# A change to a kernel

A Trainium2 kernel in raw Bass. Each change is traced through the code before it is run; then its result is given, and at the end why.

## The inputs

From the reference program:

~~~python
D_MODEL = 1024
BATCH = 1
SEQ = 1024
DEPTH = 2
GRID_W = 64
CTX_LEN = 256
N_EVEN = (DEPTH + 1) // 2
N_ODD = DEPTH // 2
EPS = 1e-6
CONV_W = 3
GLA_HEADS = 4
GLA_DK = 64
GLA_DV = 128
GLA_RANK = 16
GLA_TAU = 16.0
GLA_CHUNK = 64
GLA_QK = GLA_HEADS * GLA_DK
GLA_V = GLA_HEADS * GLA_DV
HY_WIDTH = 512
HY_EMB = 33
HY_BANDS = (HY_EMB - 1) // 2
HY_HIDDEN = 64
HY_FAST_DECAY = 0.3
HY_SLOW_DECAY = 1.5
HY_TARGET = 1e-2
EV_SPLIT = (GLA_QK, 2 * GLA_QK, 2 * GLA_QK + GLA_V, 2 * GLA_QK + 2 * GLA_V,
            2 * GLA_QK + 2 * GLA_V + GLA_RANK, 2 * GLA_QK + 2 * GLA_V + 2 * GLA_RANK)
EV_IN = 2 * GLA_QK + 2 * GLA_V + 2 * GLA_RANK + 3 * HY_WIDTH
EV_MIX = GLA_V + HY_WIDTH
SC_WIDTH = D_MODEL
N_GROUPS = 4
EXP_PER_GROUP = 8
N_EXPERTS = N_GROUPS * EXP_PER_GROUP
TOP_K = 2
D_EXPERT = 512
MOE_BLOCK = 128
kernel_name = 'hybrid_gla_hyena_shortconv_hmoe_dit'
~~~

The reference program's inputs, by name, type and shape:

~~~text
x: float32 [1, 1024, 1024]
c: float32 [1, 1024]
ctx: float32 [1, 256, 1024]
c_ctx: float32 [1024]
mod_w: float32 [2, 1024, 6144]
mod_b: float32 [2, 6144]
norm_mix: float32 [2, 1024]
norm_ffn: float32 [2, 1024]
norm_final: float32 [1024]
ev_w_in: float32 [1, 1024, 3104]
ev_w_out: float32 [1, 1024, 1024]
gla_wa_f: float32 [1, 16, 256]
gla_ba_f: float32 [1, 256]
gla_wa_b: float32 [1, 16, 256]
gla_ba_b: float32 [1, 256]
gla_norm: float32 [1, 128]
hy_conv_w: float32 [1, 3, 1536]
hy_conv_b: float32 [1, 1536]
hy_w1: float32 [1, 33, 64]
hy_b1: float32 [1, 64]
hy_f1: float32 [1, 64]
hy_w2: float32 [1, 64, 64]
hy_b2: float32 [1, 64]
hy_f2: float32 [1, 64]
hy_w3: float32 [1, 64, 1024]
hy_skip: float32 [1, 512]
od_w_in: float32 [1, 1024, 3072]
od_conv_w: float32 [1, 3, 1024]
od_w_out: float32 [1, 1024, 1024]
rt_w_grp: float32 [2, 1024, 4]
rt_b_grp: float32 [2, 4]
rt_w_exp: float32 [2, 1024, 32]
rt_b_exp: float32 [2, 32]
ex_w1: float32 [2, 32, 1024, 512]
ex_w3: float32 [2, 32, 1024, 512]
ex_w2: float32 [2, 32, 512, 1024]
~~~

## The kernel

This version passes the check below. Parts that the changes do not touch are left out, as marked.

~~~python
from contextlib import ExitStack
import concourse.bass as bass
import numpy as np
from concourse import mybir
F32 = mybir.dt.float32
I32 = mybir.dt.int32
ALU = mybir.AluOpType
ACT = mybir.ActivationFunctionType
AX = mybir.AxisListType
P = 128
D = 1024
SEQ = 1024
CTX = 256
DEPTH = 2
EPS = 1e-6
KC = D // P
TT = SEQ // P
CT = CTX // P
TOK = SEQ + CTX
HEADS, DK, DV, RANK = 4, 64, 128, 16
TAU = 16.0
CH = 64
NCH = SEQ // CH
# ... lines 24 to 28 left out
NG, EPG, NE, FE = 4, 8, 32, 512
# ... lines 30 to 32 left out
ASSIGN = 2 * SEQ
NJ = SEQ // P
CAP = 96
NP = NE * CAP // P
# ... lines 37 to 48 left out
K_ID, K_UT, K_IOTA, K_E64, K_J, K_TV, K_ONE, K_MASK, K_END = 0, 128, 256, 384, 416, 424, 432, 560, 816
def constants():
    cst = np.zeros((P, K_END), np.float32)
    p, c = np.arange(P)[:, None], np.arange(P)[None, :]
    cst[:, K_ID:K_ID + P] = p == c
    cst[:, K_UT:K_UT + P] = p < c
    cst[:, K_IOTA:K_IOTA + P] = c
    cst[:, K_E64:K_E64 + NE] = 64 - np.arange(NE)
    cst[:, K_J:K_J + NJ] = np.arange(NJ)
    cst[:, K_TV:K_TV + TT] = 2 * (np.arange(TT)[None, :] * P + p)
    cst[:, K_ONE:K_ONE + P] = 1.0
    same = (p // CH) == (c // CH)
    mask = np.stack([same & (p <= c), same & (p >= c)], 1).astype(np.int32)
    cst[:, K_MASK:K_END] = mask.reshape(P, 2 * P).view(np.float32)
    t = np.linspace(0.0, 1.0, SEQ, dtype=np.float32)
    pos = np.arange(SEQ, dtype=np.float32)
    nb = (EMB - 1) // 2
    bands = np.linspace(1e-4, nb - 1, nb, dtype=np.float32)
    ang = np.float32(2.0 * np.pi / SEQ) * pos[:, None] * bands[None]
# ... lines 68 to 73 left out
    w = np.pi * (2 * k[None, :] + 1) * np.arange(SEQ)[:, None] / 2048.0
    cs = np.stack([np.cos(w), np.sin(w)])
    fwd = cs.reshape(2, 2, P, 2, 2, KT, P).transpose(2, 5, 0, 4, 3, 1, 6)
    inv = (cs / 1024.0).reshape(2, SEQ // 4, 4, KT, P)[:, :, :, 0::2].transpose(4, 3, 0, 2, 1)
    return {
        "cst": cst, "zT": np.ascontiguousarray(z.T), "win": win,
# ... lines 80 to 82 left out
def build(nc, a, out):
    with ExitStack() as ctx:
# ... lines 85 to 89 left out
        cst = sb("constants", [P, K_END])
# ... lines 91 to 94 left out
        mod = sb("mod", [P, DEPTH, 6, KC])
        mod_ctx = sb("mod_ctx", [P, 2, KC])
        gain_x = sb("gain_x", [P, 2 * DEPTH + 1, KC])
# ... lines 98 to 110 left out
        def at(off, *dims):
            n = int(np.prod(dims))
            v = arena[:, off:off + n]
            if len(dims) == 2:
                return v.rearrange("p (a b) -> p a b", a=dims[0])
            if len(dims) == 3:
                return v.rearrange("p (a b c) -> p a b c", a=dims[0], b=dims[1])
            if len(dims) == 4:
                return v.rearrange("p (a b c d) -> p a b c d", a=dims[0], b=dims[1], c=dims[2])
            return v
        ps = ctx.enter_context(nc.psum_tensor("ps", [P, 8, 512], F32))
        def bank(b):
            return ps[:, b, :]
        ident = cst[:, K_ID:K_ID + P]
# ... lines 125 to 127 left out
        U = at(12288, KC, SEQ)
        UC = at(20480, KC, CTX)
        MIX = at(22528, KC, SEQ)
        HEAD_V = at(26624, TT + CT, GV)
        Q, K, KD = at(31744, SEQ), at(32768, TOK), at(34048, SEQ)
# ... lines 133 to 137 left out
        QP, KP = [at(43520, SEQ), at(1280, SEQ)], [at(44544, TOK), at(0, TOK)]
        HYP = [at(n, KC, P) for n in (2304, 21504, 40960)]
        X0C = at(4096, HC, SEQ)
        STAGE = [[X0C[:, 3], at(11264, SEQ)], [X0C[:, 3], at(11264, SEQ)],
                 [at(43520, SEQ), at(44544, SEQ)], [at(0, SEQ), at(1024, SEQ)]]
# ... lines 143 to 151 left out
        VX = at(8192, HC, SEQ)
        VTM = at(34816, 2, KT, HW)
        X1C = at(20480, SEQ)
        DFT = at(12288, KT, 2, 2, 4 * P)
        YF = at(12288, KT, 4, HW)
        IDFT = at(38912, 2, 2, SEQ)
# ... lines 158 to 162 left out
        PTMP = [at(20480, 2, HW), at(47104, 2, HW)]
# ... lines 164 to 172 left out
        ZT, ARG, TURNS, HH1 = at(47104, SEQ), at(46080, SEQ), at(45056, SEQ), at(44032, SEQ)
        HH2_EARLY, HH2, W3H = at(47104, SEQ), at(40960, SEQ), at(21504, SEQ)
# ... lines 175 to 177 left out
        H = at(38912, TT, D)
        GTM = at(20480, KC, SEQ)
        UQ = [[at(12288, KC, SEQ)[:, 4 * k:4 * k + 4, n * 512:(n + 1) * 512] for n in range(2)] for k in range(2)]
# ... lines 181 to 183 left out
        CGT = at(36864, 2, SEQ)
# ... lines 185 to 188 left out
        XG = at(24576, 2, D)
        XT = at(26624, 2, KC * P)
        YS = at(28672, 2, D)
        XN, VTT, SQ_OUT = at(12288, 2, D), at(14336, 2, KC * P), at(16384, 2, D)
# ... lines 193 to 198 left out
        OVER = at(33632, 2, NP - 1)
# ... lines 200 to 206 left out
        HOT0, RHS0 = at(18432, 2, TT, P), at(34592, 2, TT, NP)
# ... lines 208 to 211 left out
        SLOT_ROW = at(36272, NJ * NE).bitcast(I32)
        SLOT_TOK = at(36528, NJ * NE).bitcast(I32)
        ACTIVE_F = at(36784, NJ, NE)
        ACTIVE = at(37040, NJ * NE).bitcast(I32)
# ... lines 216 to 221 stand in the diff
        CY = at(24576, NCY, 2, D)
        GF = at(34816, D)
# ... lines 224 to 229 stand in the diff
        s_cin = sem("s_cin")
        s_x = sem("s_x")
        slab_full = [sem(f"slab_full{n}") for n in range(RING)]
# ... lines 233 to 322 left out
        hot_ready = sem("hot_ready")
        tab_mm = sem("tab_mm")
# ... lines 325 to 328 left out
        x_full = [sem(f"x_full{b}") for b in range(2)]
        x_T = sem("x_T")
        xt_ready = sem("xt_ready")
# ... lines 332 to 348 left out
        ov_xt = sem("ov_xt")
# ... lines 350 to 415 left out
        def halves_before(l, p):
            return 3 * NP * l + max(3 * p - 1, 0)
# ... lines 418 to 421 left out
        def _(sp):
# ... lines 423 to 436 left out
            def rows_in():
                sp.dma_start(cst[:], a["cst"]).then_inc(s_cin, 16)
                sp.dma_start(c_raw[:, 0], a["c"].rearrange("o (p j) -> p (o j)", j=KC)).then_inc(s_cin, 16)
                sp.dma_start(c_raw[:, 1], a["c_ctx"].rearrange("(p j) -> p j", j=KC)).then_inc(s_cin, 16)
            def moe_weights(l):
                srcs = [a["ex_w1"], a["ex_w3"], a["ex_w2"]]
                n0 = l * NP
                def weights(e, m, halves=(0, 1)):
                    for half in halves:
# ... lines 446 to 461 left out
                weights(0, 0)
                weights(1, 0)
# ... lines 464 to 470 stand in the diff
                weights(1, 2)
                for p in range(NP):
                    freed = [e + 2 for e in range(NE - 2) if last_pass(e) == p]
                    freed_down = [e + 2 for e in range(NE - 2) if last_pass(e) == p - 1]
                    if freed:
                        for m, mm in ((0, up_mm), (1, gate_mm)):
# ... lines 477 to 479 left out
                            sp.wait_ge(mm, n0 + p + 1)
                            for e in freed:
                                weights(e, m, (1,))
                    if freed_down:
# ... lines 484 to 486 left out
                        sp.wait_ge(y_mm, n0 + p)
                        for e in freed_down:
                            weights(e, 2, (1,))
            def moe_overflow(l):
                flag = sp.value_load(ANY[0:1, 0:1])
                with sp.If(flag > 0):
                    with sp.Fori(0, NJ) as t:
                        with sp.Fori(0, NE) as e:
                            n = t * NE + e
                            act_flag = sp.value_load(ACTIVE[0:1, bass.ds(n, 1)])
# ... lines 497 to 512 left out
            def combine(l):
                for b in range(2):
                    sp.wait_ge(y_out[b], 16 * (NP // 2) * (l + 1))
# ... lines 516 to 564 left out
            sp.dma_start(H, a["x"][0].rearrange("(i p) d -> p i d", p=P)).then_inc(tables_in, 16)
            for l in range(DEPTH):
# ... lines 567 to 582 left out
                sp.wait_ge(y_mm, NP * (l + 1))
# ... lines 584 to 586 left out
            for i in range(TT):
                sp.wait_ge(o_ready, i + 1)
                sp.dma_start(out[0, i * P:(i + 1) * P, :], H[:, i, :]).then_inc(s_out, 16)
            sp.wait_ge(s_out, 16 * TT)
        @block.gpsimd
        def _(pool):
# ... lines 593 to 630 left out
            def gates_out():
                pool.wait_ge(m_ready, NSEC)
                for l in range(DEPTH):
                    for g in range(2):
                        pool.dma_start(gate_rows[2 * l + g].rearrange("(p j) -> p j", j=KC), mod[:, l, 3 * g + 2])\
# ... lines 636 to 656 left out
            for t in range(2 * KT):
                pool.wait_ge(dif_ready, t + 1)
                nc.gpsimd.tensor_tensor(HDIF[:, t], HDIF[:, t], WIN[:, t], ALU.mult).then_inc(filt_win, 1)
# ... lines 660 to 670 stand in the diff
                if l or p >= 2:
                    pool.wait_ge(y_out[b], (l * NP + p - b) // 2 * 16)
                pool.indirect_dma_start(
                    rows_y, bass.IndirectOffsetOnAxis(ap=PASS_ROW[:, p:p + 1], axis=0), YS[:, b], None,
                    bounds_check=ASSIGN - 1, oob_is_err=False).then_inc(y_out[b], 16)
            def experts(l):
                for i in range(TT):
                    pool.wait_ge(xn_ready, norm_base[2 * l + 1] + i + 1)
                    pool.dma_start(rows_hn[i * P:(i + 1) * P], XN[:, i % 2]).then_inc(hn_out[i % 2], 16)
# ... lines 680 to 684 left out
                for p in range(NP):
                    if p + 4 < NP:
                        gather(l, p + 4)
                    scatter(l, p)
                for b in range(2):
                    pool.wait_ge(y_out[b], (NP // 2) * (l + 1) * 16)
            def overflow(l):
                pool.wait_ge(tab_ready, l + 1)
                flag = pool.value_load(ANY[0:1, 0:1])
                with pool.If(flag > 0):
                    pool.wait_ge(ov_tab, l + 1)
                    with pool.Fori(0, NOV) as n:
                        nc.gpsimd.tensor_copy(IDX_G[:, 2:3], SLOT_TOK[:, bass.ds(n, 1)]).then_inc(ov_idx, 1)
                        nc.gpsimd.tensor_copy(IDX_S[:, 2:3], SLOT_ROW[:, bass.ds(n, 1)]).then_inc(ov_idx, 1)
                        pool.wait_ge(ov_idx, (n + (l * NOV + 1)) * 2)
                        pool.sem_inc(waited, 1)
                        pool.indirect_dma_start(
                            XG[:, 0], None, rows_hn,
                            bass.IndirectOffsetOnAxis(ap=IDX_G[:, 2:3], axis=0),
                            bounds_check=SEQ - 1, oob_is_err=False).then_inc(ov_x[l], 16)
                        pool.wait_ge(ov_y, n + (l * NOV + 1))
                        pool.sem_inc(waited, 1)
                        pool.indirect_dma_start(
                            rows_y, bass.IndirectOffsetOnAxis(ap=IDX_S[:, 2:3], axis=0), YS[:, 0], None,
                            bounds_check=ASSIGN - 1, oob_is_err=False).then_inc(ov_out[l], 16)
# ... lines 710 to 725 left out
        def _(act):
# ... lines 727 to 741 left out
            def columns(n, target, tiles):
                l = n // 2
                for i in tiles:
                    act.wait_ge(xn_T, norm_base[n] + i + 1)
                    if i < TT:
                        g, b = gain_x[:, n], mod[:, l, 0]
                    else:
                        g, b = gain_x[:, 2 * DEPTH], mod_ctx[:, 0]
                    for j in range(KC // 2, KC):
                        ins = nc.scalar.activation(
                            target(i, j), bank(4 * (i % 2) + 1)[:, (j - 4) * P:(j - 3) * P], ACT.Identity,
# ... lines 753 to 773 left out
            def keep_gates(first, last):
                act.wait_ge(m_used, 2 * NSEC)
                for n in range(first, last):
# ... lines 777 to 792 left out
            def gla_head(h):
# ... lines 794 to 813 left out
                nc.scalar.activation(KD, BB[:, 0:SEQ], ACT.Exp, scale=-1.0 / TAU).then_inc(eb_ready, 1)
                act.wait_ge(er_ready, 3 * (h + 1))
                act.wait_ge(eb_ready, 2 * h + 1)
                nc.scalar.activation(BB[:, 0:SEQ], BB[:, 0:SEQ], ACT.Exp, scale=1.0 / TAU).then_inc(eb_ready, 1)
# ... lines 818 to 892 left out
            def squares(n, i):
# ... lines 894 to 896 left out
                nc.scalar.activation(at(32768, 2, D)[:, i % 2], H[:, i], ACT.Square, accum_out=ss[:, i:i + 1])\
# ... lines 898 to 901 left out
            def normed_rows_and_columns():
                def columns_of(i):
                    act.wait_ge(xn_T, norm_base[2] + i + 1)
                    for j in range(KC):
                        ins = nc.scalar.activation(
                            U[:, j, i * P:(i + 1) * P], bank(TURN_BANKS[i % 2][j // 4])[:, (j % 4) * P:(j % 4 + 1) * P],
                            ACT.Identity, scale=gain_x[:, 2, j:j + 1], bias=mod[:, 1, 0, j:j + 1])
# ... lines 909 to 917 left out
            def od_products():
                act.wait_ge(od_mm, 1)
                nc.scalar.activation(CGT[:, 0, 0:512], bank(0), ACT.Copy).then_inc(od_kept, 1)
                for g in range(1, 3 * NQ):
# ... lines 922 to 924 left out
                    for p, n, done in ((2, 0, 1), (1, 3, 2), (0, 2, 4)):
                        act.wait_ge(od_mm, od_before(g) + done)
# ... lines 927 to 931 left out
            def mix_and_route(l):
                n = 2 * l + 1
                nb, sb_ = norm_base[n], scale_base[n]
                def square(i):
# ... lines 936 to 938 left out
                    nc.scalar.activation(SQ_OUT[:, i % 2], H[:, i], ACT.Square, accum_out=ss[:, i:i + 1])\
# ... lines 940 to 942 left out
                    nc.scalar.activation(rstd[:, i:i + 1], rstd[:, i:i + 1], ACT.Sqrt).then_inc(root_ready, 1)
                def scaled(i):
# ... lines 945 to 952 stand in the diff
                    if i >= 2:
                        act.wait_ge(lg_mm, l * TT + i - 1)
# ... lines 955 to 963 left out
                act.wait_ge(gexp_in, 2 * l + 1)
                nc.scalar.activation(LGD, LGD, ACT.Exp).then_inc(gexp_out, 1)
# ... lines 966 to 975 stand in the diff
                    act.wait_ge(up_mm, l * NP + p + 1)
                    nc.scalar.activation(SL, bank(2), ACT.Silu).then_inc(sl_ready, 1)
                    act.wait_ge(h_T, l * NP + p + 1)
                    nc.scalar.activation(HT, bank(4), ACT.Copy).then_inc(ht_ready, 1)
            def overflow(l):
                flag = act.value_load(ANY[0:1, 0:1])
                with act.If(flag > 0):
                    with act.Fori(0, NOV) as n:
                        act_flag = act.value_load(ACTIVE[0:1, bass.ds(n, 1)])
# ... lines 985 to 1013 left out
        def _(pe):
            def slab_in(n):
                pe.wait_ge(slab_full[n % RING], 16 * slab_loads(n))
            def spare(n, b):
                for _ in range(n):
                    nc.tensor.matmul(bank(b)[:, 0:256], ident, cst[:, 0:256], start=True, stop=True)
# ... lines 1020 to 1025 left out
            def modulation():
# ... lines 1027 to 1029 left out
                nc.tensor.transpose(bank(4)[:, 0:N_ROWS], small_rows[:], ident[0:N_ROWS, 0:N_ROWS])\
                    .then_inc(rows_T, 1)
                for j in range(KC):
                    ins = nc.tensor.transpose(bank(0)[:, j * N_VEC:(j + 1) * N_VEC], VEC[:, j::KC],
                                              ident[0:N_VEC, 0:N_VEC])
                ins.then_inc(rows_T, 1)
                pe.wait_ge(silu_ready, 2)
                for n in range(NMOD):
# ... lines 1038 to 1046 left out
                    if n < NMOD - 1:
                        spare(4, 7)
# ... lines 1049 to 1051 left out
                    if n == 2:
                        fold(0)
                        spare(3, 7)
                fold(1)
            def late_columns(g):
# ... lines 1057 to 1059 left out
                for j in range(KC):
                    ins = nc.tensor.matmul(bank(7)[:, g * KC + j:g * KC + j + 1], ACC[:, g % 2, j * P:(j + 1) * P],
                                           cst[:, K_ONE:K_ONE + 1], start=True, stop=True)
                ins.then_inc(m_cols, 1)
            def transposes(n, i, xn):
# ... lines 1065 to 1068 left out
                for j in range(KC):
                    ins = nc.tensor.transpose(bank(4 * (i % 2) + j // 4)[:, (j % 4) * P:(j % 4 + 1) * P],
                                              xn[:, i % 2, j * P:(j + 1) * P], ident)
# ... lines 1072 to 1168 left out
            def gla_head(h):
# ... lines 1170 to 1176 left out
                for q in range(3):
                    for i in range(4 * q, min(4 * q + 4, TT + CT)):
                        ins = nc.tensor.transpose(bank(2 + q)[:, (i % 4) * P:(i % 4 + 1) * P],
                                                  T1[:, i * P:(i + 1) * P], ident)
# ... lines 1181 to 1203 left out
                for g in range(2):
# ... lines 1205 to 1211 left out
                    for i in range(4 * g, 4 * g + 4):
                        for c in range(2):
                            t0 = (2 * i + c) * CH
                            ins = nc.tensor.matmul(tile(4 + g, i)[c * CH:(c + 1) * CH], Q[:, t0:t0 + CH], ST[:, 2 * i + c],
# ... lines 1216 to 1225 left out
                for half in range(2):
                    for i in range(4 * half, 4 * half + 4):
                        ins = nc.tensor.transpose(bank(half)[:, (i % 4) * P:(i % 4 + 1) * P], OT[:, i], ident)
                    ins.then_inc(o_T, 1)
            def hyena_transposes(c):
# ... lines 1231 to 1240 left out
                for par in range(2):
                    for tc in range(KT):
                        ins = nc.tensor.transpose(bank(b + par)[:, tc * P:(tc + 1) * P],
                                                  VX[:, c, times(par, tc)], ident)
# ... lines 1245 to 1312 left out
            def mix_and_route(l, first, mixed):
                n = 2 * l + 1
                nb, t0 = norm_base[n], TT * l
                ones = cst[:, K_ONE:K_ONE + P]
# ... lines 1317 to 1329 left out
                def turn_rows(i):
# ... lines 1331 to 1337 left out
                    for j in range(KC):
                        ins = nc.tensor.transpose(bank(4 + j // 4)[:, (j % 4) * P:(j % 4 + 1) * P],
                                                  H[:, i, j::KC], ident)
                    ins.then_inc(xn_T, 1)
                def logits(i):
# ... lines 1343 to 1346 left out
                    else:
                        pe.wait_ge(placed, t0 + i)
# ... lines 1349 to 1353 left out
                def places(i):
                    pe.wait_ge(oh_ready, t0 + i + 1)
                    ins = nc.tensor.matmul(bank(6)[:, 64:64 + NE], cst[:, K_UT:K_UT + P], SUMOH[:, i * NE:(i + 1) * NE],
                                           start=True, stop=i == 0)
                    if i:
                        before = SUMOH[:, 0:NE] if i == 1 else RUN[:, i - 1]
# ... lines 1360 to 1366 stand in the diff
                    if i == TT - 1:
                        ins.then_inc(tab_mm, 1)
                for i in range(TT):
# ... lines 1370 to 1379 left out
                spare(2, 2)
                turn_rows(TT - 1)
                spare(4, 2)
                logits(TT - 1)
                table_of_rows(TT - 2)
                spare(12, 2)
                places(TT - 1)
# ... lines 1387 to 1392 stand in the diff
            def overflow_tables(l):
                for n in range(2 * TT):
                    pe.wait_ge(ov_hot, 2 * TT * l + n + 1)
# ... lines 1396 to 1402 left out
            def hidden_columns():
                for j in range(FC):
                    ins = nc.tensor.transpose(bank(4)[:, j * P:(j + 1) * P], HS[:, j * P:(j + 1) * P], ident)
                return ins
            def down(w, half):
                for j in range(FC):
                    ins = nc.tensor.matmul(bank(5 + half), HT[:, j * P:(j + 1) * P],
                                           w[:, j, half * 512:(half + 1) * 512],
                                           start=j == 0, stop=j == FC - 1)
# ... lines 1412 to 1425 stand in the diff
                def pass_up(p, m):
                    x = XT[:, p % 2].rearrange("p (j t) -> p j t", j=KC)
# ... lines 1428 to 1433 left out
                            ins.then_inc(half_mm, 1)
                    return ins
# ... lines 1436 to 1443 stand in the diff
                    hidden_columns().then_inc(h_T, 1)
                def pass_down(p):
                    pe.wait_ge(ht_ready, n0 + p + 1)
                    weights_in(p, 2)
                    if n0 + p:
                        pe.wait_ge(y_ready, 2 * (n0 + p))
                    for j in range(FC):
# ... lines 1451 to 1453 left out
                                                       w_slot(e % 2, 2, FC, D)[:, j, half * 512:(half + 1) * 512],
                                                       start=j == 0, stop=j == FC - 1)
# ... lines 1456 to 1462 stand in the diff
                    pass_ups(p)
                    if p:
# ... lines 1465 to 1468 left out
                spare(12, 0)
                pass_down(NP - 1)
            def overflow(l):
                flag = pe.value_load(ANY[0:1, 0:1])
                with pe.If(flag > 0):
                    overflow_tables(l)
                    with pe.Fori(0, NOV) as n:
                        act_flag = pe.value_load(ACTIVE[0:1, bass.ds(n, 1)])
# ... lines 1477 to 1484 stand in the diff
                                pe.wait_ge(ov_w[m], (n + (l * NOV + 1)) * 16)
                                up(2 + m, w_slot(0, m, KC, FE), XT[:, 0].rearrange("p (j t) -> p j t", j=KC))\
# ... lines 1487 to 1506 left out
            def shortconv():
                pe.wait_ge(ov_left, 5)
                def turn_rows(i):
# ... lines 1510 to 1513 left out
                    for j in range(KC):
                        ins = nc.tensor.transpose(bank(TURN_BANKS[i % 2][j // 4])[:, (j % 4) * P:(j % 4 + 1) * P],
                                                  XN2[:, i % 2, j * P:(j + 1) * P], ident)
# ... lines 1517 to 1547 left out
                spare(14, 0)
                for i in range(5):
                    turn_rows(i)
                    if i < 4:
                        spare(4, 0)
# ... lines 1553 to 1570 left out
                spare(11, 3)
# ... lines 1572 to 1579 left out
        def _(dve):
# ... lines 1581 to 1587 left out
            def link(ins):
                step(ins)
                settle()
# ... lines 1591 to 1615 left out
            def rows_to_columns():
                link(V.tensor_reduce(FOLD, ident.rearrange("p (g r) -> p r g", g=4)[:, 0:2], AX.X, ALU.add))
# ... lines 1618 to 1622 left out
            def modulation():
# ... lines 1624 to 1629 left out
                for s in range(2):
                    for r, dst in ((0, mod[:, 0, s]), (1, mod_ctx[:, s])):
# ... lines 1632 to 1634 left out
                gain(0, mod[:, 0, 1], V_NMIX)
# ... lines 1636 to 1638 left out
            def gain(n, scale, v):
                step(V.scalar_tensor_tensor(out=gain_x[:, n], in0=scale, scalar=1.0, in1=vec_cols[:, :, v],
# ... lines 1641 to 1653 left out
            def late_modulation():
                def columns_in(g):
                    l, s = SECTIONS[g]
                    dve.wait_ge(m_cols, g + 1)
                    V.tensor_tensor(mod[:, l, s], bank(7)[:, g * KC:(g + 1) * KC], vec_cols[:, :, 6 * l + s], ALU.add)\
# ... lines 1659 to 1687 left out
                for l in range(DEPTH):
                    if l:
                        gain(2 * l, mod[:, l, 1], V_NMIX + l)
                    gain(2 * l + 1, mod[:, l, 4], V_NFFN + l)
                settle()
            dve.wait_ge(s_cin, 48)
            for k in range(2):
                step(V.tensor_scalar(row_number[:, k], cst[:, K_TV:K_TV + TT], float(k) - FAR, None, ALU.add))
            rows_to_columns()
            norm(0, X0, at(41984, 2, D),
                 lambda i, j: U[:, j, i * P:(i + 1) * P] if i < TT else UC[:, j, (i - TT) * P:(i - TT + 1) * P],
                 lambda i, j: gain_x[:, 0 if i < TT else 2 * DEPTH, j:j + 1],
                 lambda i, j: mod[:, 0, 0, j:j + 1] if i < TT else mod_ctx[:, 0, j:j + 1], modulation)
# ... lines 1701 to 1713 left out
            def gla_head(h):
# ... lines 1715 to 1732 left out
                V.tensor_tensor(KD, K[:, 0:SEQ], KD, ALU.mult).then_inc(kr_ready, 1)
                dve.wait_ge(eb_ready, 2 * h + 2)
                dve.wait_ge(dup_act, 2 * (h + 1))
                V.tensor_tensor(Q, Q, BB[:, 0:SEQ], ALU.mult).then_inc(kr_ready, 1)
# ... lines 1737 to 1747 left out
                last = [0, 0]
                for n in range(NCC + NCH - 1):
                    for d, r in ((0, fw), (1, bw)):
# ... lines 1751 to 1753 left out
                        if n == 0:
                            last[d] = step(V.tensor_copy(dst, ds(c, r)))
                            continue
                        src = (SCTX if n < NCC else ST[:, c])[r]
                        settle(last[d])
                        last[d] = step(V.scalar_tensor_tensor(out=dst, in0=src, scalar=decay[r, c:c + 1],
# ... lines 1760 to 1763 left out
                for g in range(2):
                    dve.wait_ge(a_mm, 2 * h + g + 1)
                    mask = cst[:, K_MASK:K_END].bitcast(I32).rearrange("p (a b) -> p a b", a=2)
# ... lines 1767 to 1785 left out
            def conv(dst, src, w0, bias):
# ... lines 1787 to 1790 left out
                link(V.scalar_tensor_tensor(out=dst[:, 1:], in0=src[:, 0:SEQ - 1], scalar=w0(0), in1=dst[:, 1:],
                                            op0=ALU.mult, op1=ALU.add))
                return V.scalar_tensor_tensor(out=dst[:, 0:SEQ - 1], in0=src[:, 1:], scalar=w0(2),
                                              in1=dst[:, 0:SEQ - 1], op0=ALU.mult, op1=ALU.add)
# ... lines 1795 to 1837 left out
            for g in range(2):
                for q in (0, 2, 4, 6):
                    even, odd = USUM[g][q], USUM[g][q + 1]
                    held = UHELD[q] if g else even
                    done = 16 + 8 * g + q
# ... lines 1843 to 1845 left out
                    else:
                        dve.wait_ge(butterfly, done + 1)
# ... lines 1848 to 1850 left out
            for kt in range(KT):
# ... lines 1852 to 1861 left out
                for row, second, op in ((0, 0, ALU.subtract), (2, 2, ALU.add)):
                    t0, t1 = (PTMP[row // 2][:, q] for q in range(2))
                    step(V.tensor_tensor(y[:, row + 1], u[0], w[:, second], ALU.mult))
                    step(V.tensor_tensor(y[:, row], u[2], w[:, 2 - second], ALU.mult))
                    n = step(V.tensor_tensor(t0, u[1], w[:, second + 1], ALU.mult))
# ... lines 1867 to 1870 left out
                    link(V.tensor_tensor(t0, t0, t1, op))
                    step(V.tensor_tensor(y[:, row], y[:, row + 1], t0, ALU.add))
                    ins = V.tensor_tensor(y[:, row + 1], y[:, row + 1], t0, ALU.subtract)
# ... lines 1874 to 1888 left out
            for c in range(HC):
                for par in range(2):
                    n = 2 * c + par
                    dve.wait_ge(idft_mm, n + 1)
                    sl = slice(par, SEQ - 1 + par, 2)
# ... lines 1894 to 1900 left out
            def mix_and_route(l, tmp):
                n = 2 * l + 1
                nb, rb, t0 = norm_base[n], root_base[n], TT * l
                hots = HOTS_OF.rearrange("p (k t e) -> p k t e", k=2, t=TT)
                dve.wait_ge(gate_in, 32 * (l + 1))
                dve.wait_ge(small_in, SMALL0 + 64 * l)
# ... lines 1907 to 1912 stand in the diff
                    m = 2 * i + half
                    dve.wait_ge(out_mm, 2 * TT * l + m + 1)
                    cs = slice(half * 512, (half + 1) * 512)
                    link(V.tensor_tensor(tmp[:, half], bank(m % 4), gates[:, 0, cs], ALU.mult))
                    V.tensor_tensor(H[:, i, cs], H[:, i, cs], tmp[:, half], ALU.add).then_inc(h_ready, 1)
# ... lines 1918 to 1925 left out
                def columns_of(i):
# ... lines 1927 to 1929 left out
                    if i >= 2:
                        dve.wait_ge(lg_mm, t0 + i - 1)
                    V.tensor_copy(VTT[:, i % 2, 0:512], bank(4)).then_inc(u_ready, 1)
                def first_of(dst, values, top, n_of, key, best, value=None):
                    link(V.scalar_tensor_tensor(out=key, in0=values, scalar=top, in1=cst[:, K_E64:K_E64 + n_of],
# ... lines 1935 to 1938 left out
                def route(i):
# ... lines 1940 to 1943 left out
                    dve.wait_ge(lg_mm, t0 + i + 1)
# ... lines 1945 to 1964 left out
                def place(i):
# ... lines 1966 to 1970 left out
                    dve.wait_ge(placed, t0 + i + 1)
# ... lines 1972 to 1975 left out
                    shape = [P, 2, NP - 1]
                    link(V.scalar_tensor_tensor(
                        out=OVER, in0=slot.unsqueeze(2).to_broadcast(shape), scalar=1.0 / P,
                        in1=cst[:, K_IOTA + 1:K_IOTA + NP].unsqueeze(1).to_broadcast(shape),
                        op0=ALU.mult, op1=ALU.is_ge))
                    link(V.tensor_reduce(pass_, OVER, AX.X, ALU.add))
                    for k in range(2):
                        step(V.tensor_scalar(RHS0[:, k, i], cst[:, K_IOTA:K_IOTA + NP], PASS_OF[:, k, i:i + 1],
# ... lines 1984 to 1987 left out
                    link(V.tensor_tensor(HOT0[:, :, i], cst[:, K_IOTA:K_IOTA + P].unsqueeze(1).to_broadcast(shape),
                                         slot.unsqueeze(2).to_broadcast(shape), ALU.is_equal))
                    dve.sem_inc(hot_ready, 1)
# ... lines 1991 to 2006 left out
                route(TT - 1)
                V.tensor_tensor(LGD, LG[:, :, 0:NG], SC[:, 0].unsqueeze(2).to_broadcast([P, TT, NG]), ALU.subtract)\
# ... lines 2009 to 2016 stand in the diff
                    step(V.tensor_scalar(ACTIVE_F[:, j], bank(4)[:, 0:NE], float(CAP + P * j), None, ALU.is_gt))
                settle()
# ... lines 2019 to 2034 left out
            def overflow_tables(l):
                for b in range(2):
                    dve.wait_ge(y_out[b], 16 * (NP // 2) * (l + 1))
# ... lines 2038 to 2040 left out
                link(V.tensor_tensor(OVER_ALL, slot.unsqueeze(2).to_broadcast(shape),
                                     cst[:, K_J:K_J + NJ].unsqueeze(1).to_broadcast(shape), ALU.is_ge))
# ... lines 2043 to 2047 left out
                for n in range(2 * TT):
# ... lines 2049 to 2051 left out
                    step(V.tensor_scalar(HOT[:, k], cst[:, K_IOTA:K_IOTA + P], SC[:, 12 + k, i:i + 1], None,
                                         ALU.is_equal))
                    step(V.tensor_scalar(JEQ[:, k], cst[:, K_J:K_J + NJ], SC[:, 10 + k, i:i + 1], None, ALU.is_equal))
# ... lines 2055 to 2058 left out
                                         OV[:, k].unsqueeze(1).to_broadcast(shape), ALU.mult))
                    settle()
                    dve.sem_inc(ov_hot, 1)
# ... lines 2062 to 2082 stand in the diff
                    hidden().then_inc(hs_ready, 1)
                def pass_rows(p):
                    b = p % 2
                    if n0 + p >= 2:
                        dve.wait_ge(y_out[b], (n0 + p - b) // 2 * 16)
                    for half in range(2):
                        cs = slice(half * 512, (half + 1) * 512)
                        dve.wait_ge(y_mm, n0 + p + 1)
                        V.tensor_tensor(YS[:, b, cs], bank(5 + half), gates[:, 1, cs], ALU.mult).then_inc(y_ready, 1)
                x_cols(0)
                for p in range(NP):
                    if p + 1 < NP:
# ... lines 2095 to 2098 left out
                pass_rows(NP - 1)
            def overflow(l):
# ... lines 2101 to 2103 left out
                with dve.If(flag > 0):
                    overflow_tables(l)
                    with dve.Fori(0, NOV) as n:
# ... lines 2107 to 2113 stand in the diff
                            dve.wait_ge(ov_ymm, n + (l * NOV + 1))
                            for half in range(2):
                                cs = slice(half * 512, (half + 1) * 512)
# ... lines 2117 to 2120 left out
                        with dve.Else():
                            for s in (ov_xt, ov_hs, ov_y):
                                dve.sem_inc(s, 1)
                with dve.Else():
# ... lines 2125 to 2127 left out
                    dve.sem_inc(ov_xt, NOV)
# ... lines 2129 to 2131 left out
            def add_rows(l, i, between):
                dve.wait_ge(cy_full[i % NCY], 16 * (l * TT // NCY + i // NCY + 1))
                link(V.scalar_tensor_tensor(out=H[:, i], in0=CY[:, i % NCY, 0], scalar=GATE[:, 0, i:i + 1],
                                            in1=H[:, i], op0=ALU.mult, op1=ALU.add))
                between()
                V.scalar_tensor_tensor(out=H[:, i], in0=CY[:, i % NCY, 1], scalar=GATE[:, 1, i:i + 1],
                                       in1=H[:, i], op0=ALU.mult, op1=ALU.add).then_inc(cy_used, 1)
# ... lines 2139 to 2141 left out
            def combine_and_turn():
                def scaled(i):
# ... lines 2144 to 2147 left out
                    V.tensor_scalar(XN2[:, i % 2].rearrange("t (c p) -> t p c", p=P),
                                    H[:, i].rearrange("t (p c) -> t p c", c=KC),
# ... lines 2150 to 2157 left out
            def combine_and_finish():
                for i in range(TT + 1):
# ... lines 2160 to 2163 left out
                    if i:
# ... lines 2165 to 2168 left out
                        V.scalar_tensor_tensor(out=H[:, i - 1], in0=H[:, i - 1], scalar=rstd[:, i - 1:i], in1=GF,
                                               op0=ALU.mult, op1=ALU.mult).then_inc(o_ready, 1)
            def shortconv():
# ... lines 2172 to 2194 left out
                def plain_outputs():
                    for n in range(1, 4):
                        m, half = (1, 0, 1)[n - 1], (0, 1, 1)[n - 1]
                        dve.wait_ge(od_mm, n + 1)
                        last = step(V.tensor_copy(CGT[:, m, half * 512:(half + 1) * 512], bank(2 * m + half)))
                    settle(last)
                    dve.sem_inc(od_done, 1)
                def outputs(g):
# ... lines 2203 to 2212 left out
                    for i, (x, m, half, done) in enumerate(((bank(b + 3), 0, 1, 5), (p7, 1, 1, 5), (bank(b + 2), 1, 0, 6))):
                        dst = out[:, m, half * 512:(half + 1) * 512]
                        dve.wait_ge(od_mm, od_before(g) + done)
# ... lines 2216 to 2257 left out
def kernel(**inputs):
# ... lines 2259 to 2266 left out
    out = nc.dram_tensor("out_0_dram", (1, SEQ, D), F32, kind="ExternalOutput").ap()
# ... lines 2268 to 2270 left out
~~~

## The check

Each version is built for the chip and then run in the instruction-level simulator with its race detector on. The run must end, and the outputs must be finite and agree with the reference within bounds. A version can fail by a data race, a semaphore race, a deadlock, NaN or inf, wrong values, a read of memory that it has not written, or a refusal by the build. The simulator fills memory that was never written with NaN and refuses most reads of bytes that still belong to an earlier tile.

## Change 1, to the kernel above

~~~diff
--- before.py
+++ after.py
@@ -216,6 +216,8 @@
         ANY_F, ANY = at(37296, 4), at(37300, 4).bitcast(I32)
         GATE, PASS_F = at(37376, 2, TT), at(37376 + NP, NP)
         PASS_ROW, PASS_TOK = at(37376 + 2 * NP, NP).bitcast(I32), at(37376 + 3 * NP, NP).bitcast(I32)
+        TOK_F, PIECE_F = at(37472, NP), at(37504, 4 * NP)
+        PIECE, QUARTER = at(37600, 4 * NP).bitcast(I32), at(37696, 1)
         OVER_ALL = at(28672, 2 * TT, NJ)
         IDX_G = at(37304, 4).bitcast(I32)
         IDX_S = at(37308, 4).bitcast(I32)
@@ -224,6 +226,7 @@
         XN2, TURN_BANKS = at(20480, 2, D), ((6, 7), (1, 3))
         rows_hn = nc.dram_tensor("normed_rows", (SEQ, D), F32, kind="Internal").ap()
         filter_hidden = nc.dram_tensor("filter_hidden", (HID, SEQ), F32, kind="Internal").ap()
+        row_pieces = rows_hn.rearrange("s (g f) -> (s g) f", g=4)
         rows_y = nc.dram_tensor("expert_rows", (ASSIGN, D), F32, kind="Internal").ap()
         gate_rows = nc.dram_tensor("gate_rows", (2 * DEPTH, D), F32, kind="Internal").ap()
         s_rows = sem("s_rows")
@@ -464,7 +467,7 @@
                 sp.wait_ge(lg_mm, TT * (l + 1))
                 sp.wait_ge(hn_out[0], 16 * (TT // 2) * (l + 1))
                 sp.wait_ge(hn_out[1], 16 * (TT // 2) * (l + 1))
-                sp.wait_ge(x_full[0], 16 * (l * NP // 2 + 1))
+                sp.wait_ge(x_full[0], 64 * (l * NP // 2 + 1))
                 weights(0, 2 if l else 1)
                 weights(1, 1)
                 sp.wait_ge(tab_ready, l + 1)
@@ -660,11 +663,13 @@
             def gather(l, p):
                 b = p % 2
                 if p >= 2:
-                    pool.wait_ge(x_T, 2 * (l * NP + p - 1))
-                    pool.wait_ge(x_full[b], (l * NP + p - b) // 2 * 16)
-                pool.indirect_dma_start(
-                    XG[:, b], None, rows_hn, bass.IndirectOffsetOnAxis(ap=PASS_TOK[:, p:p + 1], axis=0),
-                    bounds_check=SEQ - 1, oob_is_err=False).then_inc(x_full[b], 16)
+                    pool.wait_ge(x_T, l * NP + p - 1)
+                    pool.wait_ge(x_full[b], (l * NP + p - b) // 2 * 64)
+                for t in range(4):
+                    pool.indirect_dma_start(
+                        XG[:, b, t * 256:(t + 1) * 256], None, row_pieces,
+                        bass.IndirectOffsetOnAxis(ap=PIECE[:, t * NP + p:t * NP + p + 1], axis=0),
+                        bounds_check=4 * SEQ - 1, oob_is_err=False).then_inc(x_full[b], 16)
             def scatter(l, p):
                 b = p % 2
                 pool.wait_ge(y_ready, 2 * (l * NP + p + 1))
@@ -945,8 +950,8 @@
                     act.wait_ge(ms_ready, sb_ + 2 * i + 2)
                     if i >= 2:
                         act.wait_ge(hn_out[i % 2], 16 * (l * (TT // 2) + i // 2))
-                    nc.scalar.activation(XN[:, i % 2].rearrange("t (c p) -> t p c", p=P),
-                                         H[:, i].rearrange("t (p c) -> t p c", c=KC), ACT.Identity,
+                    nc.scalar.activation(XN[:, i % 2].rearrange("t (g c r) -> t g c r", g=4, c=KC),
+                                         H[:, i].rearrange("t (g r c) -> t g c r", g=4, c=KC), ACT.Identity,
                                          scale=rstd[:, i:i + 1]).then_inc(xn_ready, 1)
                 def columns_of(i):
                     act.wait_ge(xn_T, nb + i + 1)
@@ -966,10 +971,10 @@
                 act.wait_ge(gexp_in, 2 * l + 2)
                 nc.scalar.activation(SC[:, 4], SC[:, 4], ACT.Exp).then_inc(gexp_out, 1)
             def experts(l):
-                act.wait_ge(x_T, 2 * (l * NP + 1))
+                act.wait_ge(x_T, l * NP + 1)
                 for j in range(KC // 2, KC):
                     ins = nc.scalar.activation(
-                        XT[:, 0, j * P:(j + 1) * P], bank(1)[:, (j - 4) * P:(j - 3) * P], ACT.Identity,
+                        XT[:, 0, j * P:(j + 1) * P], XT[:, 0, j * P:(j + 1) * P], ACT.Identity,
                         scale=gain_x[:, 2 * l + 1, j:j + 1], bias=mod[:, l, 3, j:j + 1])
                 ins.then_inc(xt_ready, 1)
                 for p in range(NP):
@@ -1360,7 +1365,7 @@
                         ins = nc.tensor.matmul(bank(6)[:, 64:64 + NE], ones, before, start=False, stop=True)
                     ins.then_inc(pos_mm, 1)
                 def table_of_rows(i):
-                    pe.wait_ge(hot_ready, t0 + i + 1)
+                    pe.wait_ge(hot_ready, t0 + l + i + 1)
                     for k in range(2):
                         ins = nc.tensor.matmul(bank(7)[:, 0:NP], HOT0[:, k, i], RHS0[:, k, i],
                                                start=i == 0 and k == 0, stop=i == TT - 1 and k == 1)
@@ -1387,6 +1392,13 @@
                 nc.tensor.matmul(bank(4)[:, 0:NE], ones, RUN[:, TT - 1], start=True, stop=True).then_inc(pos_mm, 1)
                 spare(4, 2)
                 table_of_rows(TT - 1)
+                spare(3, 2)
+                pe.wait_ge(hot_ready, t0 + l + TT + 1)
+                for t in range(4):
+                    for g in range(4):
+                        ins = nc.tensor.matmul(bank(7)[32 * g:32 * g + 32, (4 + t) * NP:(5 + t) * NP],
+                                               ident[:, 32 * t:32 * t + 32], TOK_F, start=True, stop=True)
+                ins.then_inc(tab_mm, 1)
                 spare(14, 2)
             pe.wait_ge(hmix_ready, 2 * HC)
             mix_and_route(0, (L0_OUT + 1, L0_OUT), MIX)
@@ -1412,14 +1424,6 @@
                 return ins
             def experts(l):
                 n0 = l * NP
-                def turn(p):
-                    b = p % 2
-                    pe.wait_ge(x_full[b], (n0 + p - b + 2) // 2 * 16)
-                    for j in range(KC):
-                        ins = nc.tensor.transpose(bank(j // 4)[:, (j % 4) * P:(j % 4 + 1) * P],
-                                                  XG[:, b, j * P:(j + 1) * P], ident)
-                        if j % 4 == 3:
-                            ins.then_inc(x_T, 1)
                 def weights_in(p, m):
                     for e in experts_of(p):
                         pe.wait_ge(w_full[e % 2][m], (l * NE + e - e % 2 + 2) // 2 * 32)
@@ -1436,8 +1440,6 @@
                 def pass_ups(p):
                     pe.wait_ge(xt_ready, 2 * (n0 + p + 1))
                     pass_up(p, 0).then_inc(up_mm, 1)
-                    if p + 1 < NP:
-                        turn(p + 1)
                     pass_up(p, 1).then_inc(gate_mm, 1)
                 def turn_hidden(p):
                     pe.wait_ge(hs_ready, n0 + p + 1)
@@ -1456,7 +1458,6 @@
                         if j == 1:
                             ins.then_inc(half_mm, 1)
                     ins.then_inc(y_mm, 1)
-                turn(0)
                 pe.wait_ge(h_ready, 2 * TT * (l + 1))
                 spare(5, 2)
                 for p in range(NP):
@@ -1477,8 +1478,10 @@
                         with pe.If(act_flag > 0):
                             pe.wait_ge(ov_x[l], (n + 1) * 16)
                             for j in range(KC):
-                                ins = nc.tensor.transpose(bank(j // 4)[:, (j % 4) * P:(j % 4 + 1) * P],
-                                                          XG[:, 0, j * P:(j + 1) * P], ident)
+                                for g in range(4):
+                                    ins = nc.tensor.matmul(
+                                        bank(j // 4)[32 * g:32 * g + 32, (j % 4) * P:(j % 4 + 1) * P],
+                                        XG[:, 0, g * 256 + j * 32:g * 256 + j * 32 + 32], ident, start=True, stop=True)
                             ins.then_inc(ov_xT, 1)
                             pe.wait_ge(ov_xt, n + (l * NOV + 1))
                             for m in range(2):
@@ -1907,6 +1910,11 @@
                 shape = [P, KC, NG + NE]
                 if l == 0:
                     settle()
+                twice = cst[:, K_TV:K_TV + 1]
+                link(V.tensor_scalar(QUARTER, twice, P / 2.0, None, ALU.is_ge))
+                for q in range(2, 4):
+                    link(V.scalar_tensor_tensor(out=QUARTER, in0=twice, scalar=q * P / 2.0, in1=QUARTER,
+                                                op0=ALU.is_ge, op1=ALU.add))
                 link(V.tensor_tensor(SHIFTED, w_router[:], mod[:, l, 3].unsqueeze(2).to_broadcast(shape), ALU.mult))
                 link(V.tensor_tensor(w_router[:], w_router[:], gain_x[:, n].unsqueeze(2).to_broadcast(shape), ALU.mult))
                 def residual(i, half):
@@ -2009,8 +2017,13 @@
                     .then_inc(gexp_in, 1)
                 V.tensor_tensor(SC[:, 4], SC[:, 2], SC[:, 1], ALU.subtract).then_inc(gexp_in, 1)
                 place(TT - 1)
-                dve.wait_ge(tab_mm, l + 1)
+                dve.wait_ge(tab_mm, 2 * l + 1)
                 rows_out(bank(7)[:, 0:NP], PASS_F, PASS_ROW, PASS_TOK)
+                V.tensor_copy(TOK_F, PASS_TOK).then_inc(hot_ready, 1)
+                dve.wait_ge(tab_mm, 2 * l + 2)
+                link(V.tensor_scalar(PIECE_F, bank(7)[:, 4 * NP:8 * NP], 4.0, QUARTER,
+                                     ALU.mult, ALU.add))
+                link(V.tensor_copy(PIECE, PIECE_F))
                 dve.sem_inc(row_ready, 1)
                 dve.wait_ge(pos_mm, (l + 1) * (TT + 1))
                 for j in range(NJ):
@@ -2062,21 +2075,33 @@
                 dve.wait_ge(ov_tmm, 2 * TT * (l + 1))
                 rows_out(bank(3)[:, 0:NJ * NE], SLOT_F, SLOT_ROW, SLOT_TOK)
                 dve.sem_inc(ov_tab, 1)
-            def columns_of_x(l, b, done, halves, last=KC):
-                for j in range(last):
+            def columns_of_x(l, b, done):
+                for j in range(KC):
                     ins = V.tensor_scalar(XT[:, b, j * P:(j + 1) * P],
                                           bank(j // 4)[:, (j % 4) * P:(j % 4 + 1) * P],
                                           gain_x[:, 2 * l + 1, j:j + 1], mod[:, l, 3, j:j + 1], ALU.mult, ALU.add)
-                    if j % 4 == 3 and halves or j == KC - 1:
-                        ins.then_inc(done, 1)
+                ins.then_inc(done, 1)
             def hidden():
                 return V.tensor_tensor(HS.rearrange("t (c p) -> t p c", p=P), SL.rearrange("t (p c) -> t p c", c=FC),
                                        bank(3).rearrange("t (p c) -> t p c", c=FC), ALU.mult)
             def experts(l):
                 n0 = l * NP
                 def x_cols(p):
-                    dve.wait_ge(x_T, 2 * (n0 + p + 1) - (p == 0))
-                    columns_of_x(l, p % 2, xt_ready, True, KC if p else KC // 2)
+                    b = p % 2
+                    dve.wait_ge(x_full[b], (n0 + p - b + 2) // 2 * 64)
+                    for t in range(4):
+                        ins = V.transpose(XT[:, b].rearrange("p (j t) -> p j t", j=KC)[:, :, 32 * t:32 * t + 32],
+                                          XG[:, b, t * 256:(t + 1) * 256].rearrange("p (j r) -> p j r", j=KC))
+                    ins.then_inc(x_T, 1)
+                    dve.wait_ge(x_T, n0 + p + 1)
+                    if p == 1:
+                        dve.wait_ge(xt_ready, 2 * (n0 + 1))
+                    for j in range(KC if p else KC // 2):
+                        x = XT[:, b, j * P:(j + 1) * P]
+                        ins = V.tensor_scalar(x, x, gain_x[:, 2 * l + 1, j:j + 1], mod[:, l, 3, j:j + 1],
+                                              ALU.mult, ALU.add)
+                        if j % 4 == 3:
+                            ins.then_inc(xt_ready, 1)
                 def pass_hidden(p):
                     dve.wait_ge(sl_ready, n0 + p + 1)
                     dve.wait_ge(gate_mm, n0 + p + 1)
@@ -2107,7 +2132,7 @@
                         act_flag = dve.value_load(ACTIVE[0:1, bass.ds(n, 1)])
                         with dve.If(act_flag > 0):
                             dve.wait_ge(ov_xT, n + (l * NOV + 1))
-                            columns_of_x(l, 0, ov_xt, False)
+                            columns_of_x(l, 0, ov_xt)
                             dve.wait_ge(ov_sl, n + (l * NOV + 1))
                             dve.wait_ge(ov_up, n * 2 + (l * NOV * 2 + 2))
                             hidden().then_inc(ov_hs, 1)
~~~

### Trace

1. The diff, hunk by hunk.
- Arena names: TOK_F 37472, PIECE_F 37504, PIECE 37600, QUARTER 37696; DRAM view `row_pieces` of rows_hn.
- SP: the x_full[0] wait goes from units of 16 to 64.
- Pool gather: four DMAs of 256 columns, indices from PIECE, new x_T and x_full counts.
- ACT: XN is stored in (g c r) order; the first-pass half columns now come from XT in place.
- PE: hot_ready counts gain l; 16 small matmuls go into bank 7; `turn` is removed; overflow transposes become matmuls.
- DVE: QUARTER, TOK_F, PIECE_F and PIECE are built; tab_mm counts 2 per layer; columns_of_x is reduced; x_cols transposes 32x32 blocks.

2. Space in the small tables. NP = 32*96/128 = 24. GATE is 37376 to 37392, and PASS_TOK is 37448 to 37472. TOK_F ends at 37496, PIECE_F at 37600, PIECE at 37696, QUARTER at 37697. H starts at 38912, so the printed table names do not collide. CGT, 36864 to 38912, does cover them in layer 1; step 9 takes that up.

3. Does the row layout match? H's rearrange gives feature 256g + 8r + c, stored at 256g + 32c + r. Column layout needs feature = 8*partition + j. With partition 32g + r and j = c, it is the same number. The views have three free dims with identical shapes [4, 8, 32]. `row_pieces` has 4096 rows of 256, and piece 4*token + g is the run that starts at 256g of that token.

4. Are the indices right? `twice` is 2p. The comparisons with 64, 128 and 192 add up to p//32. The matmul with ident[:, 32t:32t+32] as lhsT puts TOK_F[32t+q] on partition 32g+q, at columns (4+t)*24. Multiplying by 4 and adding QUARTER gives 4*token + g at column t*24 + p, the column that gather reads. For t = 0 this is columns 96 to 119 of bank 7, for t = 3 columns 168 to 191, inside 4*NP:8*NP. Token 1023 with g = 3 gives 4095, the bound itself. An empty slot whose token is at least SEQ gives at least 4096 and stays out of bounds.

5. Who orders bank 7? table_of_rows(7) increments tab_mm to 2l+1, and DVE then reads 0:NP. The TOK_F copy comes after rows_out and increments hot_ready. PE waits for t0+l+9 before it writes the bank again. In layer 0 hot_ready is 8 after the places and 9 after the copy; layer 1 starts at t0+l = 9 and reaches 18. The thresholds agree. Each of the 16 matmuls has start=True; the Trainium skill's PSUM page says that clears bits over bank and quadrant, not data, so earlier slices survive. The output start at partition 96 is a legal column tile. Does TOK_F read an unsettled PASS_TOK? The body of rows_out is left out, but before the change both of its callers followed it with a bare `sem_inc` that publishes the tables. DVE reads the slices only after tab_mm 2l+2, and PIECE is linked before row_ready.

6. The gather counts. Each pass adds 64 to x_full[b]. p = 0 and p = 1 wait for 64, p = 2 for 128, p = 23 for (23-1+2)//2*64 = 768, and layer 1's first for 13*64 = 832. The pool waits for the previous 64 before it starts the next group, so partial completions cannot stand in for one another. XG reuse at p = 2 needs pass 0's transposes: x_T >= n0+1, which is the formula. At p = 23 it is n0+22, the count after pass 21. SP's wait has the same unit.

7. The block transpose. Input XG[32g+q, 256t+32j+r] goes to XT[32g+r, 128j+32t+q]; source and destination are [128, 8, 32], both in SBUF. The skill says the Vector engine transposes independent 32x32 blocks. Four instructions fill all 1024 columns. x_T rides on the fourth, and DVE waits for it before scaling in place. ACT waits for l*NP+1 and takes j 4 to 7, while DVE takes 0 to 3, so the halves are disjoint. The `p == 1` wait for 2*(n0+1) keeps DVE's next increments from passing for ACT's. At pass 23 the total is 48 per layer, as PE expects.

8. Removing `turn` removes a wait: did x_T also protect XT from being overwritten while PE still read it? x_cols(p+1) writes the slot of pass p-1. The preceding pass_hidden(p-1) waited for gate_mm >= n0+p, the last matmul of pass p-1 on that slot. For p = 1, x_cols(2) follows pass_hidden(0), which waits for gate_mm n0+1. For p = 0, slot 1 has no reader in this layer, and the mixing matmuls over MIX or GTM were passed through out_mm. The loop's call order lies partly in unprinted lines 2095 to 2098, but its printed head puts x_cols before the work of the pass. Is there a cycle? The pool at p waits for x_cols(p+2), which needs gather(p+2), issued two turns earlier, and row passes that need only scatter(p-3). None forms. Banks 0 and 1 lose `turn` and its readers in the passes, and PE still waits for h_ready before pass_up.

9. QUARTER is written at the start of mix_and_route, earlier than its neighbours. In layer 0 VTM covers 37696, but the forward transform has long read it. In layer 1 CGT[:, 0, 832] is the same word. Its last readers are in omitted shortconv lines. If DVE reads it last, a wait or an explicit drain is needed before the write; if another engine does, a wait is needed that is not printed. This stays a residual doubt, not a finding.

10. Overflow. The matmul of XG[:, 0, 256g+32j : +32] against ident lands on partitions 32g, columns of j, the same layout as the new rows. `ins` is still the last one for ov_xT. columns_of_x increments once at its end, as the overflow count expects.

11. Immediates and operands: the PSUM input with a [P,1] SBUF scalar, the int32 casts and the scalar_tensor_tensor in place are ordinary Vector forms. SBUF inputs start at partition 0 throughout.

12. Forecast: every printed count and layout closes. The riskiest new access is the transpose into XT while PE may still read the slot, closed by `dve.wait_ge(gate_mm, n0 + p + 1)` in the preceding pass. The remaining doubts are the early QUARTER word under CGT, and how the build takes the three-dimensional transpose. A pass is expected.

Verdict before the run: it passes the check (chance of passing: 77 in 100).

### Result

The version passed the check. It also gave the right result on a Trainium2 chip.

## Why change 1 passed

A near version failed with a semaphore race:

~~~text
SemaphoreRace: DVE (I-13851) increments semaphore 215:xt_ready from 2 to 3 and is not ordered after PE (I-5237)'s wait for it >= 2, which can be met by Activation (I-2720) (incremented it to 2) and also by this update: on hardware the wait may pass after either.
~~~

From that version to this one:

~~~diff
--- before.py
+++ after.py
@@ -2095,4 +2095,6 @@
                     ins.then_inc(x_T, 1)
                     dve.wait_ge(x_T, n0 + p + 1)
+                    if p == 1:
+                        dve.wait_ge(xt_ready, 2 * (n0 + 1))
                     for j in range(KC if p else KC // 2):
                         x = XT[:, b, j * P:(j + 1) * P]
~~~

In pass 0 `xt_ready` has two producers: Activation scales the upper half of XT and DVE the lower, and PE waits for `2 * (n0 + p + 1)`, which is 2 in layer 0. From pass 1 on, DVE makes both increments. The kernel before the change made DVE wait on `x_T` from PE's `turn(p + 1)`, which PE issued after that wait and after `pass_up(p, 0)`, so the third increment, DVE's, came after PE had passed. The change removes `turn`. Now `x_T` comes from DVE's own transposes and holds DVE behind neither PE nor Activation; Activation still waits on it.

Without the lines that differ, DVE can run `x_cols(1)` as soon as `x_full[1]` shows that its rows have arrived. Its increment could take the place of Activation's, and PE could pass with columns 4 to 7 of pass 0 unscaled. The message names this pair: DVE's step from 2 to 3 against PE's wait for >= 2.

`if p == 1: dve.wait_ge(xt_ready, 2 * (n0 + 1))` closes it. DVE adds nothing more until both halves of pass 0 have counted, 2 in layer 0 and 50 in layer 1. Later passes have one producer. The rule comes from the message: an increment that could meet a wait in place of another engine's must be ordered.

The trace in hindsight. The forecast was right. Step 7 decided it: it says the `p == 1` wait keeps DVE's increments "from passing for ACT's", which the near run confirms. Step 12 ranks the XT slot reuse as riskiest instead.

Step 6 is false where it says "The pool waits for the previous 64 before it starts the next group": the code has this only under `if p >= 2:`, so passes 0 and 1 of layer 1 have no such wait inside `gather`.

Steps 5, 8 and 9 rested partly on left-out lines: the body of `rows_out`, the middle of DVE's pass loop, and the last readers of CGT. The pass and the right result on the chip settle the doubts about QUARTER and the three-dimensional transpose for these inputs. The result does not show whether the overflow branch ran.

To carry over. When a change moves work off an engine whose signal used to hold back a producer, check every semaphore that this producer shares with another engine: its next increment must not be able to stand in for the other's in a wait still pending.
